# A change to a kernel

A Trainium2 kernel in raw Bass for eight cores. Each change is traced through the code before it is run; then its result is given, and at the end why.

## The inputs

From the reference program:

~~~python
D_MODEL = 1024
BATCH = 1
SEQ = 512
DEPTH = 1
BRANCH_WIDTH = D_MODEL // 2
A_DK = 64
A_DV = 2 * A_DK
A_HEADS = BRANCH_WIDTH // A_DV
A_QK = A_HEADS * 2 * A_DK
B_DK = 64
B_DV = 64
B_HEADS = BRANCH_WIDTH // B_DV
B_GROUPS = 2
B_HPG = B_HEADS // B_GROUPS
CMP_LEN = 32
CMP_STRIDE = 16
SLC_LEN = 64
SLC_TOPK = 16
WIN = 512
PHI_HIDDEN = 256
N_NSA_BRANCH = 3
C_WIDTH = BRANCH_WIDTH
C_WINDOWS = (2, 4, 8, 16)
C_GROUPS = len(C_WINDOWS)
C_GDIM = C_WIDTH // C_GROUPS
N_BRANCH = 3
Q_BLOCK = 128
EPS = 1e-6
NEG_INF = -1e30
BIG = 1e30
SPLIT_SIZES = (A_QK, A_QK, BRANCH_WIDTH, BRANCH_WIDTH,
               B_HEADS * B_DK, N_NSA_BRANCH * 2 * B_GROUPS * B_DK,
               B_HEADS * N_NSA_BRANCH, BRANCH_WIDTH,
               C_WIDTH, C_WIDTH,
               N_BRANCH * D_MODEL)
N_IN = sum(SPLIT_SIZES)
kernel_name = 'hybrid_diff_nsa_pool_block'
_drawn_inputs = setup_inputs
def setup_inputs(seed: int = 0) -> dict:
    key = jax.random.key(seed)
    ks = jax.random.split(key, 20)
    L, D = DEPTH, D_MODEL
    nrm = lambda k, shape, s: jax.random.normal(k, shape, jnp.float32) * s
    return {
        'x': nrm(ks[0], (BATCH, SEQ, D), 1.0),
        'norm_g': 1.0 + nrm(ks[1], (L, D), 0.1),
        'w_in': nrm(ks[2], (L, D, N_IN), D ** -0.5),
        'a_q_g': 1.0 + nrm(ks[3], (L, A_DK), 0.1),
        'a_k_g': 1.0 + nrm(ks[4], (L, A_DK), 0.1),
        'a_lam': nrm(ks[5], (L, 4, A_DK), 0.1),
        'a_subln_g': 1.0 + nrm(ks[6], (L, A_DV), 0.1),
        'b_q_g': 1.0 + nrm(ks[7], (L, B_DK), 0.1),
        'b_k_g': 1.0 + nrm(ks[8], (L, N_NSA_BRANCH, B_DK), 0.1),
        'b_cmp_pos': nrm(ks[9], (L, 2, CMP_LEN, B_DK), 0.1),
        'b_phi_w1': nrm(ks[10], (L, 2, CMP_LEN * B_DK, PHI_HIDDEN), (CMP_LEN * B_DK) ** -0.5),
        'b_phi_w2': nrm(ks[11], (L, 2, PHI_HIDDEN, B_DK), PHI_HIDDEN ** -0.5),
        'c_w': nrm(ks[12], (L, C_GROUPS, C_GDIM, C_GDIM), C_GDIM ** -0.5),
        'c_scale': 1.0 + nrm(ks[13], (L, C_WIDTH), 0.1),
        'w_branch': nrm(ks[14], (L, N_BRANCH, BRANCH_WIDTH, D), BRANCH_WIDTH ** -0.5),
        'w_out': nrm(ks[15], (L, D, D), D ** -0.5),
    }
def setup_inputs(seed=0):
    import zlib
    import numpy as np
    out = dict(_drawn_inputs(seed))
    spreads = {}
    factors = {'a_lam': 17.954, 'b_q_g': 8.0, 'b_k_g': 8.0, 'b_cmp_pos': 6.185, 'a_k_g': 2.889}
    for name, (base, spread) in spreads.items():
        noise = np.random.default_rng([zlib.crc32(name.encode()), seed]).standard_normal(out[name].shape)
        drawn = base * np.exp(spread * noise) if base else spread * noise
        out[name] = __import__('jax').numpy.asarray(drawn.astype(out[name].dtype))
    for name, factor in factors.items():
        out[name] = (out[name] * factor).astype(out[name].dtype)
    return out
~~~

## The kernel

This version passes the check below. Parts that the changes do not touch are left out, as marked.

~~~python
import math
from contextlib import ExitStack
import numpy as np
import concourse.bass as bass
from concourse import mybir
F32, F32R, BF16 = mybir.dt.float32, mybir.dt.float32r, mybir.dt.bfloat16
ALU, ACT, AX = mybir.AluOpType, mybir.ActivationFunctionType, mybir.AxisListType
P = 128
NCORES = 8
EPS, NEG = 1e-6, -1e30
G, HALO = 2, 16
CMP_STRIDE = 16
LAM_INIT = 0.8 - 0.6 * math.exp(-0.3 * 0)
WINDOWS = (2, 4, 8, 16)
STREAM = """sw.0 sw.1 bq.0 bq.1 ag.0 ag.1 aq.0 aq.1 cmp.0 bg.0 bg.1 cg.0 ak.0 cg.1 mg0.0 mg0.1 mg0.2 ak.1 mg0.3 ph.0 ph.1 ph.2 ph.3
    mg1.0 av.0 mg1.1 mg1.2 mg1.3 cu.0 av.1 cu.1 mg2.0 mg2.1 mg2.2 mg2.3 wb2.0 wb2.1 wb1.0 wb1.1 wb0.0 wb0.1 wo.0 wo.1 wo.2 wo.3""".split()
ITEM = 2048
SCHEDULE = """
    x 0, split sw 0, x 1, split sw 1, x 2, split sw 2, x 3, split sw 3, kv sw 0, x 4, x 5, split sw 4, kv sw 1, x 6, x 7, split sw 5,
    kv sw 2, ownh, ssq 0, ssum 0, split sw 6, kv sw 3, ssq 1, ssum 1, split sw 7, kv sw 4, consts, kv sw 5, own bq.0, sums,
    kv sw 6, osum, own bq.1, qs bq, kv sw 7, rdiag, kd sw 0, ks sw 0, own ag.0, qn bq, kd sw 1, ks sw 1, kn sw 0, bbg, kd sw 2, ks sw 2, kn sw 1,
    qtr bq, kd sw 3, ks sw 3, drain bbg, qtd bq, gates, own ag.1, kn sw 2, drain ag, split cmp 0, kn sw 3, own aq.0, gate ag, ktr sw 0, ktd sw 0,
    own aq.1, split cmp 1, qs aq, cmp 0, ktr sw 1, ktd sw 1, qn aq, split cmp 2, cmp 1, rrow, own bg.0, split cmp 3,
    sc 4, mx 4, cmp 2, split ak 0, ps 4, own bg.1, drain bg, qtr aq, qtd aq, cmp 3, split ak 1, pt 4, ptd 4, sc 5, mx 5, own cg.0,
    cmpd 0, cmpd 1, gate bg, split ak 2, ps 5, own cg.1, kv ak 0, drain cg, split ak 3, pt 5, ptd 5, sc 6, mx 6, xb 0, xb 1, gate cg, kv ak 1, ps 6,
    own mg0.0, pt 6, ptd 6, sc 7, mx 7, split ak 4, gtr bg, kv ak 2, ps 7, own mg0.1, own mg0.2, pt 7, ptd 7, split ak 5, sc 8, mx 8,
    kv ak 3, ps 8, own mg0.3, drain mg0, pv 0, drain pv0, split ak 6, own ph.0, pt 8, ptd 8, sc 9, mx 9, kv ak 4, ps 9, split ak 7,
    own ph.1, pt 9, ptd 9, sc 10, mx 10, kv ak 5, ps 10, own ph.2, pt 10, ptd 10, sc 11, mx 11, late, own ph.3, drain ph, split av 0, kv ak 6,
    ps 11, own mg1.0, htr, pt 11, ptd 11, split av 1, kv ak 7, phi2, kd ak 0, ks ak 0, own mg1.1, kd ak 1, ks ak 1,
    kd ak 2, kn ak 0, ks ak 2, pv 1, drain pv1, kd ak 3, kn ak 1, ks ak 3, split av 2, own mg1.2, kctr, kv av 0, kn ak 2, ktr ak 0, ktd ak 0,
    split av 3, kn ak 3, csc, kv av 1, cps, ktr ak 1, ktd ak 1, own mg1.3, drain mg1, split av 4, kv av 2, cpt, ktr ak 2, ktd ak 2,
    own cu.0, pv 2, drain pv2, split av 5, kv av 3, ktr ak 3, ktd ak 3, own cu.1, drain cu, split av 6, kv av 4, sc 0, mx 0, gtr cg, ps 0, pool,
    drain pool, split av 7, kv av 5, pt 0, ptd 0, sc 1, mx 1, cw, drain cw, ps 1, own mg2.0, kv av 6, pt 1, ptd 1, sc 2, mx 2, ps 2,
    own mg2.1, kv av 7, pt 2, ptd 2, sc 3, mx 3, ps 3, kd av 0, kd av 1, own mg2.2, kd av 2, kd av 3, own mg2.3, drain mg2, pt 3, ptd 3,
    own wb2.0, pva, own wb2.1, oas, merge 2, oan, own wb1.0, own wb1.1, otr, otd, merge 1,
    own wb0.0, merge0 0, own wb0.1, mtr 0, merge0 1, own wo.0, mtr 1, own wo.1, own wo.2, final 0, own wo.3, final 1
"""
NCONST = 8 + 1 + 32 + 4
def hybrid_trunk(nc, xc, wst, misc_in, late_in, xr_in, out):
    D, SEQ = xc.shape[1] // 512 * 128, 512
    NT, NK, Q, DK = SEQ // P, D // P, out.shape[0], 64
    QH = Q + HALO
    BW = D // 2
    AH = BW // (2 * DK)
    BH = BW // DK
    HPG = BH // G
    CP = SEQ // CMP_STRIDE
    NCMP = CP - 1
    CMP_LEN = 2 * CMP_STRIDE
    LP = CMP_LEN // 2
    HID, NH = 256, 2
    NG = 3 * HPG
    HB = BW // 2
    NSLOT, NUNIT = 7, 4
    UNIT = 512
    NROWS = 12 * DK
    def parse(text):
        return tuple(int(w) if w.isdigit() else w for w in text.split())
    steps = [parse(t) for t in SCHEDULE.split(",")]
    steps = [s if len(s) > 1 else s + (0,) for s in steps]
    def chunk_of(name):
        return name.split(".")[0]
    KV = ("sw", "cmp", "ak", "av")
    OWN = [n for n in STREAM if chunk_of(n) not in KV]
    assert OWN == [s[1] for s in steps if s[0] == "own"]
    SPLITS = [s[1:] for s in steps if s[0] == "split"]
    kv_steps = [s[1:] if s[0] == "kv" else ("cmp", s[1]) for s in steps if s[0] in ("kv", "cmp")]
    assert SPLITS == kv_steps
    kv_tiles = [(c, t) for c in KV for t in range(2 if c == "cmp" else NT)]
    LAST = {"sw": 7, "cmp": 3, "ak": 7, "av": 7}
    k_tiles = [("sw", t) for t in range(NT)] + [("ak", t) for t in range(NT)]
    chunks = []
    for s in steps:
        c = {"own": lambda: chunk_of(s[1]), "pv": lambda: f"pv{s[1]}"}.get(s[0], lambda: s[0])()
        if s[0] in ("own", "bbg", "pv", "pva", "pool", "cw") and c not in chunks:
            chunks.append(c)
    SMALL = [c for c in chunks if c in ("bbg", "pva", "pool", "cw") or c[:2] == "pv"]
    TANHS = [s[1] for s in steps if s[0] == "drain" and s[1] in ("ag", "bg", "cg", "ph")]
    MGS = [s[1] for s in steps if s[0] == "drain" and s[1][:2] == "mg"]
    def drains_dve():
        for s in steps:
            if s[0] == "qn":
                yield s[1]
            elif s[0] == "drain" and s[1] in ("ph", "cw", "pv0", "pv1", "pv2"):
                yield s[1]
            elif s[0] == "oan":
                yield "pva"
            elif s[0] == "merge":
                yield f"wb{s[1]}"
            elif s[0] == "merge0" and s[1] == 1:
                yield "wb0"
    DVE_DRAINED = list(drains_dve())
    sq_jobs = [("k",) + s[1:] if s[0] == "ks" else s for s in steps if s[0] in ("ks", "qs", "oas")]
    assert [j[1:] for j in sq_jobs if j[0] == "k"] == [s[1:] for s in steps if s[0] == "kd" and s[1] != "av"]
    assert [s[1:] for s in steps if s[0] == "kn"] == k_tiles
    TR_KINDS = ("osum", "sums", "rrow", "ktr", "qtr", "pt", "gtr", "otr", "htr", "phi2", "kctr", "cpt", "mtr")
    tr_jobs = [s for s in steps if s[0] in TR_KINDS]
# ... lines 98 to 101 left out
    units = [("A", h, h, h) for h in range(AH)] + [("S", a, AH + a, 0) for a in range(HPG)] + \
# ... lines 103 to 105 left out
    with ctx:
        def sem(name):
            return ctx.enter_context(nc.semaphore(name))
        def sb(name, shape, dt, c=ctx):
            return c.enter_context(nc.sbuf_tensor(name, shape, dt))
        ring = sb("ring", [P, NSLOT, ITEM], F32)
        kv_hi, kv_lo = sb("kv_hi", [P, NUNIT, UNIT], F32R), sb("kv_lo", [P, NUNIT, UNIT], F32R)
        early = ExitStack()
        KB_hi, KB_lo = sb("KB_hi", [P, 2, SEQ], F32R, early), sb("KB_lo", [P, 2, SEQ], F32R, early)
        early.close()
        early = ExitStack()
        late = sb("late_sb", [P, 4 * P + 4 * Q], F32, early)
        pT, oC, oBg = (sb(n, [P, 4, Q], F32, early) for n in ("pT", "oC", "oBg"))
        acc = sb("acc", [P, BW], F32, early)
        early.close()
        sb("all_of_KB", [P, 4 * SEQ], F32)
        early = ExitStack()
        kn = sb("kn", [P, NT * BW], F32, early)
        early.close()
        vA, vB = sb("vA", [P, NT, BW], F32), sb("vB", [P, NT, 2, P], F32)
        Q_hi, Q_lo = sb("Q_hi", [P, AH + HPG, P], F32R), sb("Q_lo", [P, AH + HPG, P], F32R)
        ho = sb("ho", [P, NK, QH], F32)
        Pr = sb("Pr", [P, 2, SEQ], F32)
        sqk = sb("sqk", [P, 2, BW], F32)
        rall = sb("rall", [P, SEQ], F32)
        S = [sb(f"S_{b}", [P, BW], F32) for b in range(3)]
        U = sb("U", [QH, BW], F32)
# ... lines 133 to 145 left out
        early = ExitStack()
        xall = sb("xall", [P, NK, SEQ], F32, early)
        early.close()
        T2 = sb("T2", [P, 2, G, SEQ], F32)
        X = sb("X", [P, LP, 2, G * CP], F32)
        early = ExitStack()
        WT = sb("WT", [P, AH, NT, Q], F32, early)
        early.close()
        PT = sb("PT", [P, NT, HPG, P], F32)
        early = ExitStack()
        misc = sb("misc_sb", [P, misc_in.shape[1]], F32, early)
# ... lines 157 to 161 left out
        early = ExitStack()
        xr, y_, mT = sb("xr_sb", [P, BW], F32, early), sb("y_", [P, BW], F32, early), sb("mT", [P, NK, Q], F32, early)
        oA = sb("oA", [P, 4, Q], F32, early)
        early.close()
        hT_hi, hT_lo = sb("hT_hi", [P, NK, SEQ], F32R), sb("hT_lo", [P, NK, SEQ], F32R)
        PS = ctx.enter_context(nc.psum_tensor("PS", [P, 8, 512], F32))
        B_OWN, B_SC, B_TR = 4, 6, 7
# ... lines 169 to 188 left out
        gcol, qp, pos, cs = cin[:, 0:NK], cin[:, NK:NK + 1], cin[:, NK + 1:NK + 1 + 2 * LP], cin[:, NK + 1 + 2 * LP:]
        cw, band = late[:, 0:4 * P], late[:, 4 * P:4 * P + 4 * Q]
        def col(a, n=1):
            return st[:, a:a + n]
        rt, ro, r80, mt, mo, m80, e2, e2o, hro = col(0, 4), col(4), col(5), col(6, 4), col(10), col(11), col(12, 4), col(16), col(17)
# ... lines 194 to 197 left out
        PARTS = [(0, 1), (1, 2), (2, 4), (4, 6), (6, 8)]
        def part(k):
            return [i for i, (a, b) in enumerate(PARTS) if a <= k < b][0]
# ... lines 201 to 204 left out
        misc_done, late_done, xr_done, stored = sem("misc_done"), sem("late_done"), sem("xr_done"), sem("stored")
        pool_consts, pool_first, dve_consts = sem("pool_consts"), sem("pool_first"), sem("dve_consts")
        hT_hi_done, hT_lo_done, hi_done, lo_done, used_kv = (sem(n) for n in ("hT_hi_done", "hT_lo_done", "hi_done", "lo_done", "used_kv"))
        ho_done, sqo_done, sso_done, mo_done, ro_done = (sem(n) for n in ("ho_done", "sqo_done", "sso_done", "mo_done", "ro_done"))
        sqx_done, ssum_done, mt_done, rt_done, diag_done, rrow_done = (sem(n) for n in (
            "sqx_done", "ssum_done", "mt_done", "rt_done", "diag_done", "rrow_done"))
        kv_made, k_copied, kn_done, va_done, t2_half, t2_done = (sem(n) for n in ("kv_made", "k_copied", "kn_done", "va_done", "t2_half", "t2_done"))
        sq_done, ss_done, rk_done = sem("sq_done"), sem("ss_done"), sem("rk_done")
        tr_made, tr_hi, tr_free = sem("tr_made"), sem("tr_hi"), sem("tr_free")
        used_own, small_made, dve_drained = sem("used_own"), sem("small_made"), sem("dve_drained")
# ... lines 215 to 222 left out
        def linker(eng, s):
            n = [0]
            def link(ins):
                n[0] += 1
                ins.then_inc(s, 1)
                eng.wait_ge(s, n[0])
            return link
        def slot_of(name):
            return STREAM.index(name) % NSLOT
        def wait_loaded(eng, name):
            n = STREAM.index(name)
            eng.wait_ge(ring_in[n % NSLOT], 16 * (n // NSLOT + (0 if n % NSLOT < 2 else 1)))
        def wait_own(eng, name):
            eng.wait_ge(used_own, OWN.index(name) + 1)
        def last_item(c):
            return [n for n in OWN if chunk_of(n) == c][-1]
        def wait_made(eng, c):
            if c in SMALL:
                eng.wait_ge(small_made, SMALL.index(c) + 1)
            else:
                wait_own(eng, last_item(c))
        TAIL_BANK = {"wb2": 2, "wb1": 3, "wb0": 0, "wo": 1}
        ALTERNATING = [c for c in chunks if c not in TAIL_BANK]
        def own_bank(c):
            if c in TAIL_BANK:
                return PS[:, TAIL_BANK[c], :]
            return PS[:, B_OWN + ALTERNATING.index(c) % 2, :]
        def wait_own_bank(eng, c):
            if c in TAIL_BANK:
                eng.wait_ge(va_done, NT)
            elif ALTERNATING.index(c) >= 2:
                wait_drained(eng, ALTERNATING[ALTERNATING.index(c) - 2])
        def half_bank(c, h):
            return (own_bank(c) if h == 0 else PS[:, B_OWN + (0 if c == "wb0" else 1), :])[:, 0:HB]
        def wait_drained(eng, c):
            if c in ("ag", "bg", "cg"):
                eng.wait_ge(th_made, TANHS.index(c) + 1)
            elif c in MGS:
                eng.wait_ge(mg_done, MGS.index(c) + 1)
            elif c == "cu":
                eng.wait_ge(u_done, 1)
            elif c == "bbg":
                eng.wait_ge(g3_tanh, 1)
            elif c == "pool":
                eng.wait_ge(pT_done, 1)
            else:
                eng.wait_ge(dve_drained, DVE_DRAINED.index(c) + 1)
        def raw_of(c, k):
            per = 4
            name = f"{c}.{k // per}"
            return name, ring[:, slot_of(name), (k % per) * UNIT:(k % per + 1) * UNIT]
        def unit(c, k):
            return SPLITS.index((c, k))
        def wait_unit_used(eng, u):
            c, k = SPLITS[u]
            if k == LAST[c]:
                eng.wait_ge(kv_made, kv_tiles.index((c, 1 if c == "cmp" else NT - 1)) + 1)
            else:
                eng.wait_ge(used_kv, len([1 for c_, k_ in SPLITS[:u + 1] if k_ != LAST[c_]]))
        def wait_kv_made(eng, c, t):
            eng.wait_ge(kv_made, kv_tiles.index((c, t)) + 1)
        def wait_kn(eng, c, t):
            eng.wait_ge(kn_done, k_tiles.index((c, t)) + 1)
        def wait_copied(eng, c, t):
            eng.wait_ge(k_copied, k_tiles.index((c, t)) + 1)
        def kn_of(c, t):
            n = BW if c == "ak" else HB
            return kn[:, t * n:(t + 1) * n]
        KV_ALL = len(kv_tiles)
        def wait_bank_free(eng, c, t):
            if c == "cmp" or (c == "ak" and t >= 2):
                wait_copied(eng, "sw", t)
            elif c == "ak":
                eng.wait_ge(t2_half, t + 1)
            elif c == "av":
                wait_copied(eng, "ak", t)
        tr_bank = PS[:, B_TR, :]
        def wait_tr_made(eng, job):
            eng.wait_ge(tr_made, tr_jobs.index(job) + 1)
        def wait_tr_free(eng, job):
            if tr_jobs.index(job):
                eng.wait_ge(tr_free, tr_jobs.index(job))
        def wait_tr_drained(eng, job):
            eng.wait_ge(tr_free, tr_jobs.index(job) + 1)
        def free_tr(ins):
            ins.then_inc(tr_free, 1)
        def wait_hi(eng, job):
            eng.wait_ge(tr_hi, hi_jobs.index(job) + 1)
        def halves(v):
            return v[:, 0:4 * Q].rearrange("p (j m q) -> p m j q", j=2, m=2)
        def four(v):
            return v.rearrange("p (m j) q -> p m j q", m=2)
        def bc(v, shape):
            while len(v.shape) < len(shape):
                v = v.unsqueeze(len(v.shape))
            return v.broadcast_to(shape)
        def blocks_of(eng, c):
            for g in range(G):
                b = T2[:, c, g, :]
                src = bass.AP(b.tensor, b.offset, [list(b.ap[0]), [2, LP], [CMP_STRIDE, NCMP]])
                ins = eng.tensor_tensor(X[:, :, c, g * CP:g * CP + NCMP], src,
                                        bc(pos[:, c * LP:(c + 1) * LP], [P, LP, NCMP]), ALU.add)
            return ins
        def store(eng, n, h):
            eng.dma_start(out[:, n * BW + h * HB:n * BW + (h + 1) * HB], acc[n * Q:(n + 1) * Q, h * HB:(h + 1) * HB]).then_inc(stored, 16)
        block = ctx.enter_context(nc.Block())
        @block.sync
        def _(sp):
            def x_part(i):
                a, b = PARTS[i]
                sp.dma_start(xall[:, a:b, :].rearrange("p k t -> p (k t)"), xc[:, NCONST + a * SEQ:NCONST + b * SEQ]).then_inc(x_in[i], 16)
            def sw_part(i):
                a, b = PARTS[i]
                r = slice((a % 4) * UNIT, (a % 4 + b - a) * UNIT)
                sp.dma_start(ring[:, a // 4, r], wst[a // 4, :, r]).then_inc(sw_in[i], 16)
# ... lines 338 to 341 left out
            for n, name in enumerate(STREAM):
                if n < 2:
                    continue
                if n >= NSLOT:
                    was = STREAM[n - NSLOT]
                    c = chunk_of(was)
                    if c in KV:
                        sp.wait_ge(lo_done, unit(c, 4 * int(was.split(".")[1]) + 3) + 1)
                    else:
                        wait_own(sp, was)
                sp.dma_start(ring[:, n % NSLOT, :], wst[n]).then_inc(ring_in[n % NSLOT], 16)
            for h in range(2):
                sp.wait_ge(out_done, h + 1)
                store(sp, 0, h)
            sp.wait_ge(stored, 16 * 4)
        @block.gpsimd
        def _(pool):
# ... lines 359 to 373 left out
            def power(dst, src, scale, add):
                link(pool.tensor_scalar(dst, src, scale, add, ALU.mult, ALU.add))
                return pool.tensor_tensor(dst, dst, half_pow[0:dst.shape[0], :].broadcast_to(list(dst.shape)), ALU.pow)
# ... lines 377 to 432 left out
        def _(act):
# ... lines 434 to 437 left out
            for step in steps:
# ... lines 439 to 468 left out
                elif kind == "kd":
                    t = step[2]
                    wait_kv_made(act, a, t)
                    bank = PS[:, t, :]
                    act.wait_ge(rt_done, 1)
                    if a == "av":
                        wait_tr_made(act, ("ktr", "ak", NT - 1))
                        if t == NT - 1:
                            act.dma_start(xr[:, :], xr_in).then_inc(xr_done, 16)
                        act.activation(vA[:, t, :], bank, ACT.Copy, scale=rt[:, t:t + 1]).then_inc(va_done, 1)
                        continue
                    j = sq_jobs.index(("k",) + step[1:])
                    parts = bank.rearrange("p (b v n) -> p b v n", b=2, v=2)
                    k_ = kn_of(a, t)
# ... lines 483 to 485 left out
                    else:
                        wait_tr_made(act, ("ktr", "sw", 1))
                        ins = act.activation(k_, bank, ACT.Copy)
                    ins.then_inc(k_copied, 1)
                    wait_copied(act, a, t)
                    if j >= 2:
                        act.wait_ge(ss_done, j - 1)
                    act.activation(sqk[:, j % 2, 0:k_.shape[1]], k_, ACT.Square).then_inc(sq_done, 1)
                elif kind == "qs":
                    wait_made(act, a)
                    j = sq_jobs.index(step)
                    if j >= 2:
                        act.wait_ge(ss_done, j - 1)
                    act.activation(sqk[:, j % 2, 0:HB], own_bank(a)[:, 0:HB], ACT.Square).then_inc(sq_done, 1)
                elif kind == "oas":
                    wait_made(act, "pva")
                    j = sq_jobs.index(step)
                    if j >= 2:
                        act.wait_ge(ss_done, j - 1)
                    act.activation(sqk[:, j % 2, 0:HB], own_bank("pva")[:, 0:HB], ACT.Square).then_inc(sq_done, 1)
                elif kind == "ktd":
                    job = ("ktr",) + step[1:]
                    wait_tr_made(act, job)
                    t = step[2]
                    if a == "ak":
                        act.activation(KA_hi[:, :, t * P:(t + 1) * P], tr_bank.rearrange("p (b s) -> p b s", b=AH), ACT.Copy).then_inc(tr_hi, 1)
                    else:
                        act.activation(KB_hi[:, :, 2 * t * P:2 * (t + 1) * P].rearrange("p b (t s) -> p t b s", t=2),
# ... lines 514 to 564 left out
                elif kind == "ptd":
                    job = ("pt", a)
                    wait_tr_made(act, job)
                    if units[a][0] == "A":
                        if a == 0:
                            wait_made(act, "pv1")
                        free_tr(act.activation(WT[:, a, :, :], tr_bank[:, 0:NT * Q].rearrange("p (k q) -> p k q", k=NT), ACT.Copy))
                    else:
                        if units[a][0] == "W":
                            wait_made(act, "pv0")
                        free_tr(act.activation(PT[:, :, units[a][1], :], tr_bank.rearrange("p (k q) -> p k q", k=NT), ACT.Copy))
# ... lines 576 to 625 left out
        def _(dve):
            link = linker(dve, dve_link)
            def low(dst, src, hi):
                return dve.tensor_tensor(dst, src, hi.bitcast(F32), ALU.subtract)
            for step in steps:
# ... lines 631 to 731 left out
                    src = halves(tr_bank)
                    low(four(Q_lo[0:Q, u0:u0 + 4, 0:Q]), src[0:Q], four(Q_hi[0:Q, u0:u0 + 4, 0:Q]))
                    free_tr(low(four(Q_lo[Q:2 * Q, u0:u0 + 4, Q:2 * Q]), src[Q:2 * Q], four(Q_hi[Q:2 * Q, u0:u0 + 4, Q:2 * Q])))
                elif kind == "gates":
                    v = G3[:, :, :].rearrange("p a j -> p (a j)")
                    dve.wait_ge(g3_tanh, 1)
                    link(dve.tensor_scalar(v, v, 1.0, 0.5, ALU.add, ALU.mult))
# ... lines 739 to 787 left out
                elif kind == "oan":
                    j = sq_jobs.index(("oas", 0))
                    dve.wait_ge(rk_done, j + 1)
                    t = y_[:, 0:HB]
                    dve.wait_ge(kv_made, KV_ALL)
                    link(dve.tensor_tensor(t.rearrange("p (h d) -> p h d", h=2), own_bank("pva")[:, 0:HB].rearrange("p (h d) -> p h d", h=2),
                                           bc(rk[:, j % 4, 0:2], [P, 2, 2 * DK]), ALU.mult))
                    dve.sem_inc(dve_drained, 1)
                    link(dve.tensor_tensor(zag[:, :], zag[:, :], t, ALU.mult))
# ... lines 797 to 846 left out
                    link(dve.scalar_tensor_tensor(y_[:, h], S[0][:, h], 1.0, half_bank("wb0", a), ALU.add, ALU.mult))
# ... lines 848 to 856 left out
                    dve.tensor_tensor(acc[:, h], half_bank("wo", a), xr[:, h], ALU.add).then_inc(out_done, 1)
        @block.tensor
        def _(pe):
            pe.wait_ge(pool_consts, 1)
            def rows_(n):
                return slice(n * Q, (n + 1) * Q)
            def own_piece(name):
# ... lines 864 to 892 left out
                    for k in range(4 * i, 4 * i + 4):
                        o = (k % 4) * BW
                        ins = pe.matmul(bank[0:QH, :], ho[:, k, :], w[:, o:o + BW], start=k == 0, stop=k == NK - 1)
                elif c in ("wb1", "wb2"):
                    for k in range(2 * i, 2 * i + 2):
                        for n in range(2):
                            o = (k % 2) * D + n * BW
# ... lines 900 to 932 left out
            def small_bank(c):
                wait_own_bank(pe, c)
                return own_bank(c)
            def three(o, s, m, start, stop):
                pe.matmul(o, s[0], m[0], start=start, stop=False)
                pe.matmul(o, s[0], m[1], start=False, stop=False)
                return pe.matmul(o, s[1], m[0], start=False, stop=stop)
            def transposes(step, views):
                wait_tr_free(pe, step)
                for i, v in enumerate(views):
                    n = v.shape[0]
                    ins = pe.transpose(tr_bank[0:v.shape[1], i * n:(i + 1) * n], v, ident[0:n, 0:n])
                ins.then_inc(tr_made, 1)
            def blocks(z, n):
                return [z[:, i * P:(i + 1) * P] for i in range(n)]
            for step in steps:
# ... lines 949 to 1050 left out
                elif kind == "pv":
# ... lines 1052 to 1058 left out
                    else:
                        wait_tr_drained(pe, ("cpt", 0))
                        for g in range(G):
                            ins = pe.matmul(bank[rows_(g), 0:HB].rearrange("p (a q) -> p a q", a=HPG), Vrep[:, rows_(g)],
                                            PTc[:, :, rows_(g)], start=True, stop=True)
                    ins.then_inc(small_made, 1)
                elif kind == "pva":
                    bank = small_bank("pva")
                    wait_tr_drained(pe, ("pt", AH - 1))
                    pe.wait_ge(va_done, NT)
                    for j in range(2):
                        for t in range(NT):
                            for m in range(2):
                                h = 2 * m + j
                                ins = pe.matmul(bank[rows_(m), j * P:(j + 1) * P], WT[:, h, t, :], vA[:, t, h * P:(h + 1) * P],
                                                start=t == 0, stop=t == NT - 1)
                    ins.then_inc(small_made, 1)
                elif kind == "pool":
                    bank = small_bank("pool")
                    pe.wait_ge(u_done, 1)
# ... lines 1079 to 1111 left out
def by_k(w, per):
    k, n = w.shape[0] // P, w.shape[1]
    return w.reshape(k // per, per, P, n).transpose(0, 2, 1, 3).reshape(k // per, P, per * n)
def kernel(x, norm_g, w_in, a_q_g, a_k_g, a_lam, a_subln_g, b_q_g, b_k_g, b_cmp_pos, b_phi_w1, b_phi_w2, c_w, c_scale,
           w_branch, w_out):
    from concourse.bass_utils import run_bass_kernel_spmd
    S, D = x.shape[1:]
    q, bw, dk = S // NCORES, D // 2, 64
# ... lines 1120 to 1124 left out
    def pairs(v):
        return v.reshape(-1, G, bw // (dk * G), dk).transpose(0, 2, 1, 3).reshape(-1, bw)
    widths["bq"], widths["bg"] = pairs(widths["bq"]), pairs(widths["bg"])
    bank = {n: by_k(widths[n], 8 if n == "cmp" else 4) for n in ("aq", "ak", "av", "ag", "bq", "cmp", "sw", "bg", "cu", "cg")}
# ... lines 1129 to 1133 left out
    wst = np.stack([bank[n.split(".")[0]][int(n.split(".")[1])] for n in STREAM])
    def columns(v):
        return v.reshape(D // P, P, -1).transpose(1, 0, 2).reshape(P, -1)
    xT = x[0].T
    padded = np.concatenate([np.zeros((D, HALO), x.dtype), xT], axis=1)
    rows = np.concatenate([v.reshape(-1) for v in (a_q_g, a_k_g, b_q_g, b_k_g, a_subln_g, a_lam)])
    w2 = b_phi_w2[0].reshape(2, 2, P, dk).transpose(2, 0, 1, 3).reshape(P, -1)
    wst = np.ascontiguousarray(wst)
    maps = []
    for c in range(NCORES):
        t = np.arange(c * q, (c + 1) * q)
        band = np.zeros((P, 4, q), np.float32)
# ... lines 1146 to 1149 left out
        maps.append({"xc": np.concatenate([norm_g[0].reshape(D // P, P).T, np.tile(t, 2)[:, None],
# ... lines 1151 to 1153 left out
                     "misc": np.concatenate([columns(padded[:, c * q:c * q + q + HALO]), columns(widths["bbg"]),
                                             np.broadcast_to(rows, (P, rows.size)), w2], axis=1),
                     "late": np.concatenate([c_w[0].transpose(1, 0, 2).reshape(P, -1), band.reshape(P, -1)], axis=1),
                     "xr": np.ascontiguousarray(x[0, c * q:(c + 1) * q].reshape(q, 2, bw).transpose(1, 0, 2).reshape(P, bw))})
    nc = bass.Bass("TRN2", target_bir_lowering=False)
    names = ["xc", "wst", "misc", "late", "xr"]
    args = [nc.dram_tensor(n, list(maps[0][n].shape), F32, kind="ExternalInput").ap() for n in names]
    args.append(nc.dram_tensor("out", [q, D], F32, kind="ExternalOutput").ap())
    hybrid_trunk(nc, *args)
# ... lines 1163 to 1165 left out
~~~

## The check

Each version is built for the chip and then run in the instruction-level simulator with its race detector on. The run must end, and the outputs must be finite and agree with the reference within bounds. A version can fail by a data race, a semaphore race, a deadlock, NaN or inf, wrong values, a read of memory that it has not written, or a refusal by the build. The simulator fills memory that was never written with NaN and refuses most reads of bytes that still belong to an earlier tile. The race detector takes semaphore waits and drains, with what follows from them, as order. Queue order serves between TensorE's matmuls and transposes, except in the row-tile case below; on another engine it does not order a compute instruction's write after an earlier compute instruction's read, whatever the distance. It also counts as data races, when nothing orders them, two engines on one PSUM bank and 32-partition quadrant, reads included; two matmuls from different row tiles of one tiling mode into one bank and quadrant; and two Pool instructions in which different Q7 cores both read or both write the same 16 partitions, the cores being counted from each operand's start partition. A wait on an engine's compute instruction covers its earlier compute instructions. Most reads of SBUF or PSUM bytes last written under another tensor's name are refused, padding included.

## Change 1, to the kernel above

~~~diff
--- before.py
+++ after.py
@@ -13,11 +13,11 @@
 LAM_INIT = 0.8 - 0.6 * math.exp(-0.3 * 0)
 WINDOWS = (2, 4, 8, 16)
 STREAM = """sw.0 sw.1 bq.0 bq.1 ag.0 ag.1 aq.0 aq.1 cmp.0 bg.0 bg.1 cg.0 ak.0 cg.1 mg0.0 mg0.1 mg0.2 ak.1 mg0.3 ph.0 ph.1 ph.2 ph.3
-    mg1.0 av.0 mg1.1 mg1.2 mg1.3 cu.0 av.1 cu.1 mg2.0 mg2.1 mg2.2 mg2.3 wb2.0 wb2.1 wb1.0 wb1.1 wb0.0 wb0.1 wo.0 wo.1 wo.2 wo.3""".split()
+    mg1.0 mg1.1 mg1.2 mg1.3 cu.0 cu.1 mg2.0 mg2.1 mg2.2 mg2.3 wb2.0 wb2.1 av.0 av.1 wb1.0 wb1.1 wb0.0 wb0.1 wo.0 wo.1 wo.2 wo.3""".split()
 ITEM = 2048
 SCHEDULE = """
     x 0, split sw 0, x 1, split sw 1, x 2, split sw 2, x 3, split sw 3, kv sw 0, x 4, x 5, split sw 4, kv sw 1, x 6, x 7, split sw 5,
-    kv sw 2, ownh, ssq 0, ssum 0, split sw 6, kv sw 3, ssq 1, ssum 1, split sw 7, kv sw 4, consts, kv sw 5, own bq.0, sums,
+    kv sw 2, ssq 0, ssum 0, split sw 6, kv sw 3, ssq 1, ssum 1, split sw 7, kv sw 4, ownh, kv sw 5, consts, own bq.0, sums,
     kv sw 6, osum, own bq.1, qs bq, kv sw 7, rdiag, kd sw 0, ks sw 0, own ag.0, qn bq, kd sw 1, ks sw 1, kn sw 0, bbg, kd sw 2, ks sw 2, kn sw 1,
     qtr bq, kd sw 3, ks sw 3, drain bbg, qtd bq, gates, own ag.1, kn sw 2, drain ag, split cmp 0, kn sw 3, own aq.0, gate ag, ktr sw 0, ktd sw 0,
     own aq.1, split cmp 1, qs aq, cmp 0, ktr sw 1, ktd sw 1, qn aq, split cmp 2, cmp 1, rrow, own bg.0, split cmp 3,
@@ -25,18 +25,19 @@
     cmpd 0, cmpd 1, gate bg, split ak 2, ps 5, own cg.1, kv ak 0, drain cg, split ak 3, pt 5, ptd 5, sc 6, mx 6, xb 0, xb 1, gate cg, kv ak 1, ps 6,
     own mg0.0, pt 6, ptd 6, sc 7, mx 7, split ak 4, gtr bg, kv ak 2, ps 7, own mg0.1, own mg0.2, pt 7, ptd 7, split ak 5, sc 8, mx 8,
     kv ak 3, ps 8, own mg0.3, drain mg0, pv 0, drain pv0, split ak 6, own ph.0, pt 8, ptd 8, sc 9, mx 9, kv ak 4, ps 9, split ak 7,
-    own ph.1, pt 9, ptd 9, sc 10, mx 10, kv ak 5, ps 10, own ph.2, pt 10, ptd 10, sc 11, mx 11, late, own ph.3, drain ph, split av 0, kv ak 6,
-    ps 11, own mg1.0, htr, pt 11, ptd 11, split av 1, kv ak 7, phi2, kd ak 0, ks ak 0, own mg1.1, kd ak 1, ks ak 1,
-    kd ak 2, kn ak 0, ks ak 2, pv 1, drain pv1, kd ak 3, kn ak 1, ks ak 3, split av 2, own mg1.2, kctr, kv av 0, kn ak 2, ktr ak 0, ktd ak 0,
-    split av 3, kn ak 3, csc, kv av 1, cps, ktr ak 1, ktd ak 1, own mg1.3, drain mg1, split av 4, kv av 2, cpt, ktr ak 2, ktd ak 2,
-    own cu.0, pv 2, drain pv2, split av 5, kv av 3, ktr ak 3, ktd ak 3, own cu.1, drain cu, split av 6, kv av 4, sc 0, mx 0, gtr cg, ps 0, pool,
-    drain pool, split av 7, kv av 5, pt 0, ptd 0, sc 1, mx 1, cw, drain cw, ps 1, own mg2.0, kv av 6, pt 1, ptd 1, sc 2, mx 2, ps 2,
-    own mg2.1, kv av 7, pt 2, ptd 2, sc 3, mx 3, ps 3, kd av 0, kd av 1, own mg2.2, kd av 2, kd av 3, own mg2.3, drain mg2, pt 3, ptd 3,
-    own wb2.0, pva, own wb2.1, oas, merge 2, oan, own wb1.0, own wb1.1, otr, otd, merge 1,
+    own ph.1, pt 9, ptd 9, sc 10, mx 10, kv ak 5, ps 10, own ph.2, pt 10, ptd 10, sc 11, mx 11, late, own ph.3, drain ph, kv ak 6,
+    ps 11, own mg1.0, htr, pt 11, ptd 11, kv ak 7, phi2, kd ak 0, ks ak 0, own mg1.1, kd ak 1, ks ak 1,
+    kd ak 2, kn ak 0, ks ak 2, pv 1, drain pv1, kd ak 3, kn ak 1, ks ak 3, own mg1.2, xn, kctr, kn ak 2, ktr ak 0, ktd ak 0,
+    kn ak 3, own mg1.3, drain mg1, csc, ktr ak 1, ktd ak 1, own cu.0, cps, ktr ak 2, ktd ak 2, own cu.1, drain cu, cpt,
+    ktr ak 3, ktd ak 3, pv 2, drain pv2, own mg2.0, sc 0, mx 0, gtr cg, ps 0, pool,
+    drain pool, pt 0, ptd 0, sc 1, mx 1, cw, drain cw, ps 1, own mg2.1, pt 1, ptd 1, sc 2, mx 2, ps 2,
+    own mg2.2, pt 2, ptd 2, sc 3, mx 3, ps 3, own mg2.3, drain mg2, own wb2.0, pt 3, ptd 3, own wb2.1, merge 2,
+    wx 0, wxd 0, wx 1, wxd 1, wx 2, wxd 2, wx 3, wxd 3, wx 4, wxd 4, wx 5, wxd 5, wx 6, wxd 6, wx 7, wxd 7,
+    own av.0, own av.1, oas, oan, own wb1.0, own wb1.1, otr, otd, merge 1,
     own wb0.0, merge0 0, own wb0.1, mtr 0, merge0 1, own wo.0, mtr 1, own wo.1, own wo.2, final 0, own wo.3, final 1
 """
 NCONST = 8 + 1 + 32 + 4
-def hybrid_trunk(nc, xc, wst, misc_in, late_in, xr_in, out):
+def hybrid_trunk(nc, xc, wst, misc_in, late_in, xr_in, xn_in, out):
     D, SEQ = xc.shape[1] // 512 * 128, 512
     NT, NK, Q, DK = SEQ // P, D // P, out.shape[0], 64
     QH = Q + HALO
@@ -60,21 +61,21 @@
     steps = [s if len(s) > 1 else s + (0,) for s in steps]
     def chunk_of(name):
         return name.split(".")[0]
-    KV = ("sw", "cmp", "ak", "av")
+    KV = ("sw", "cmp", "ak")
     OWN = [n for n in STREAM if chunk_of(n) not in KV]
     assert OWN == [s[1] for s in steps if s[0] == "own"]
     SPLITS = [s[1:] for s in steps if s[0] == "split"]
     kv_steps = [s[1:] if s[0] == "kv" else ("cmp", s[1]) for s in steps if s[0] in ("kv", "cmp")]
     assert SPLITS == kv_steps
     kv_tiles = [(c, t) for c in KV for t in range(2 if c == "cmp" else NT)]
-    LAST = {"sw": 7, "cmp": 3, "ak": 7, "av": 7}
+    LAST = {"sw": 7, "cmp": 3, "ak": 7}
     k_tiles = [("sw", t) for t in range(NT)] + [("ak", t) for t in range(NT)]
     chunks = []
     for s in steps:
         c = {"own": lambda: chunk_of(s[1]), "pv": lambda: f"pv{s[1]}"}.get(s[0], lambda: s[0])()
-        if s[0] in ("own", "bbg", "pv", "pva", "pool", "cw") and c not in chunks:
+        if s[0] in ("own", "bbg", "pv", "pool", "cw") and c not in chunks:
             chunks.append(c)
-    SMALL = [c for c in chunks if c in ("bbg", "pva", "pool", "cw") or c[:2] == "pv"]
+    SMALL = [c for c in chunks if c in ("bbg", "pool", "cw") or c[:2] == "pv"]
     TANHS = [s[1] for s in steps if s[0] == "drain" and s[1] in ("ag", "bg", "cg", "ph")]
     MGS = [s[1] for s in steps if s[0] == "drain" and s[1][:2] == "mg"]
     def drains_dve():
@@ -84,14 +85,14 @@
             elif s[0] == "drain" and s[1] in ("ph", "cw", "pv0", "pv1", "pv2"):
                 yield s[1]
             elif s[0] == "oan":
-                yield "pva"
+                yield "av"
             elif s[0] == "merge":
                 yield f"wb{s[1]}"
             elif s[0] == "merge0" and s[1] == 1:
                 yield "wb0"
     DVE_DRAINED = list(drains_dve())
     sq_jobs = [("k",) + s[1:] if s[0] == "ks" else s for s in steps if s[0] in ("ks", "qs", "oas")]
-    assert [j[1:] for j in sq_jobs if j[0] == "k"] == [s[1:] for s in steps if s[0] == "kd" and s[1] != "av"]
+    assert [j[1:] for j in sq_jobs if j[0] == "k"] == [s[1:] for s in steps if s[0] == "kd"]
     assert [s[1:] for s in steps if s[0] == "kn"] == k_tiles
     TR_KINDS = ("osum", "sums", "rrow", "ktr", "qtr", "pt", "gtr", "otr", "htr", "phi2", "kctr", "cpt", "mtr")
     tr_jobs = [s for s in steps if s[0] in TR_KINDS]
@@ -119,10 +120,8 @@
         acc = sb("acc", [P, BW], F32, early)
         early.close()
         sb("all_of_KB", [P, 4 * SEQ], F32)
-        early = ExitStack()
-        kn = sb("kn", [P, NT * BW], F32, early)
-        early.close()
-        vA, vB = sb("vA", [P, NT, BW], F32), sb("vB", [P, NT, 2, P], F32)
+        kn = sb("kn", [P, NT * BW], F32)
+        vB = sb("vB", [P, NT, 2, P], F32)
         Q_hi, Q_lo = sb("Q_hi", [P, AH + HPG, P], F32R), sb("Q_lo", [P, AH + HPG, P], F32R)
         ho = sb("ho", [P, NK, QH], F32)
         Pr = sb("Pr", [P, 2, SEQ], F32)
@@ -149,7 +148,7 @@
         T2 = sb("T2", [P, 2, G, SEQ], F32)
         X = sb("X", [P, LP, 2, G * CP], F32)
         early = ExitStack()
-        WT = sb("WT", [P, AH, NT, Q], F32, early)
+        WT = sb("WT", [P, NT, AH, Q], F32, early)
         early.close()
         PT = sb("PT", [P, NT, HPG, P], F32)
         early = ExitStack()
@@ -162,6 +161,7 @@
         early = ExitStack()
         xr, y_, mT = sb("xr_sb", [P, BW], F32, early), sb("y_", [P, BW], F32, early), sb("mT", [P, NK, Q], F32, early)
         oA = sb("oA", [P, 4, Q], F32, early)
+        xn, PHT = sb("xn_sb", [P, NT, D], F32, early), sb("PHT", [P, NK, AH, Q], F32, early)
         early.close()
         hT_hi, hT_lo = sb("hT_hi", [P, NK, SEQ], F32R), sb("hT_lo", [P, NK, SEQ], F32R)
         PS = ctx.enter_context(nc.psum_tensor("PS", [P, 8, 512], F32))
@@ -208,7 +208,8 @@
         ho_done, sqo_done, sso_done, mo_done, ro_done = (sem(n) for n in ("ho_done", "sqo_done", "sso_done", "mo_done", "ro_done"))
         sqx_done, ssum_done, mt_done, rt_done, diag_done, rrow_done = (sem(n) for n in (
             "sqx_done", "ssum_done", "mt_done", "rt_done", "diag_done", "rrow_done"))
-        kv_made, k_copied, kn_done, va_done, t2_half, t2_done = (sem(n) for n in ("kv_made", "k_copied", "kn_done", "va_done", "t2_half", "t2_done"))
+        kv_made, k_copied, kn_done, t2_half, t2_done = (sem(n) for n in ("kv_made", "k_copied", "kn_done", "t2_half", "t2_done"))
+        xn_done, wx_made, wx_drained = sem("xn_done"), sem("wx_made"), sem("wx_drained")
         sq_done, ss_done, rk_done = sem("sq_done"), sem("ss_done"), sem("rk_done")
         tr_made, tr_hi, tr_free = sem("tr_made"), sem("tr_hi"), sem("tr_free")
         used_own, small_made, dve_drained = sem("used_own"), sem("small_made"), sem("dve_drained")
@@ -241,7 +242,7 @@
                 eng.wait_ge(small_made, SMALL.index(c) + 1)
             else:
                 wait_own(eng, last_item(c))
-        TAIL_BANK = {"wb2": 2, "wb1": 3, "wb0": 0, "wo": 1}
+        TAIL_BANK = {"wb1": 3, "wb0": 0, "wo": 1}
         ALTERNATING = [c for c in chunks if c not in TAIL_BANK]
         def own_bank(c):
             if c in TAIL_BANK:
@@ -249,7 +250,7 @@
             return PS[:, B_OWN + ALTERNATING.index(c) % 2, :]
         def wait_own_bank(eng, c):
             if c in TAIL_BANK:
-                eng.wait_ge(va_done, NT)
+                eng.wait_ge(wx_drained, NK)
             elif ALTERNATING.index(c) >= 2:
                 wait_drained(eng, ALTERNATING[ALTERNATING.index(c) - 2])
         def half_bank(c, h):
@@ -294,8 +295,10 @@
                 wait_copied(eng, "sw", t)
             elif c == "ak":
                 eng.wait_ge(t2_half, t + 1)
-            elif c == "av":
-                wait_copied(eng, "ak", t)
+        WX_ORDER = [s[1] for s in steps if s[0] == "wx"]
+        assert WX_ORDER == [s[1] for s in steps if s[0] == "wxd"] == [0, 1, 2, 3, 4, 5, 6, 7]
+        def wx_bank(k):
+            return PS[:, k % 4, (k // 4) * AH * Q:(k // 4 + 1) * AH * Q]
         tr_bank = PS[:, B_TR, :]
         def wait_tr_made(eng, job):
             eng.wait_ge(tr_made, tr_jobs.index(job) + 1)
@@ -347,6 +350,8 @@
                     c = chunk_of(was)
                     if c in KV:
                         sp.wait_ge(lo_done, unit(c, 4 * int(was.split(".")[1]) + 3) + 1)
+                    elif c == "av":
+                        wait_own(sp, "av.1")
                     else:
                         wait_own(sp, was)
                 sp.dma_start(ring[:, n % NSLOT, :], wst[n]).then_inc(ring_in[n % NSLOT], 16)
@@ -471,12 +476,6 @@
                     wait_kv_made(act, a, t)
                     bank = PS[:, t, :]
                     act.wait_ge(rt_done, 1)
-                    if a == "av":
-                        wait_tr_made(act, ("ktr", "ak", NT - 1))
-                        if t == NT - 1:
-                            act.dma_start(xr[:, :], xr_in).then_inc(xr_done, 16)
-                        act.activation(vA[:, t, :], bank, ACT.Copy, scale=rt[:, t:t + 1]).then_inc(va_done, 1)
-                        continue
                     j = sq_jobs.index(("k",) + step[1:])
                     parts = bank.rearrange("p (b v n) -> p b v n", b=2, v=2)
                     k_ = kn_of(a, t)
@@ -491,6 +490,14 @@
                     if j >= 2:
                         act.wait_ge(ss_done, j - 1)
                     act.activation(sqk[:, j % 2, 0:k_.shape[1]], k_, ACT.Square).then_inc(sq_done, 1)
+                elif kind == "xn":
+                    act.wait_ge(kv_made, KV_ALL)
+                    for h in range(2):
+                        act.dma_start(xn[:, 2 * h:2 * h + 2, :].rearrange("p t d -> p (t d)"), xn_in[h]).then_inc(xn_done, 16)
+                    act.dma_start(xr[:, :], xr_in).then_inc(xr_done, 16)
+                elif kind == "wxd":
+                    act.wait_ge(wx_made, a + 1)
+                    act.activation(PHT[:, a, :, :].rearrange("p h q -> p (h q)"), wx_bank(a), ACT.Copy, scale=gcol[:, a:a + 1]).then_inc(wx_drained, 1)
                 elif kind == "qs":
                     wait_made(act, a)
                     j = sq_jobs.index(step)
@@ -498,11 +505,11 @@
                         act.wait_ge(ss_done, j - 1)
                     act.activation(sqk[:, j % 2, 0:HB], own_bank(a)[:, 0:HB], ACT.Square).then_inc(sq_done, 1)
                 elif kind == "oas":
-                    wait_made(act, "pva")
+                    wait_made(act, "av")
                     j = sq_jobs.index(step)
                     if j >= 2:
                         act.wait_ge(ss_done, j - 1)
-                    act.activation(sqk[:, j % 2, 0:HB], own_bank("pva")[:, 0:HB], ACT.Square).then_inc(sq_done, 1)
+                    act.activation(sqk[:, j % 2, 0:HB], own_bank("av")[:, 0:HB], ACT.Square).then_inc(sq_done, 1)
                 elif kind == "ktd":
                     job = ("ktr",) + step[1:]
                     wait_tr_made(act, job)
@@ -565,11 +572,7 @@
                 elif kind == "ptd":
                     job = ("pt", a)
                     wait_tr_made(act, job)
-                    if units[a][0] == "A":
-                        if a == 0:
-                            wait_made(act, "pv1")
-                        free_tr(act.activation(WT[:, a, :, :], tr_bank[:, 0:NT * Q].rearrange("p (k q) -> p k q", k=NT), ACT.Copy))
-                    else:
+                    if units[a][0] != "A":
                         if units[a][0] == "W":
                             wait_made(act, "pv0")
                         free_tr(act.activation(PT[:, :, units[a][1], :], tr_bank.rearrange("p (k q) -> p k q", k=NT), ACT.Copy))
@@ -732,6 +735,11 @@
                     src = halves(tr_bank)
                     low(four(Q_lo[0:Q, u0:u0 + 4, 0:Q]), src[0:Q], four(Q_hi[0:Q, u0:u0 + 4, 0:Q]))
                     free_tr(low(four(Q_lo[Q:2 * Q, u0:u0 + 4, Q:2 * Q]), src[Q:2 * Q], four(Q_hi[Q:2 * Q, u0:u0 + 4, Q:2 * Q])))
+                elif kind == "ptd" and units[a][0] == "A":
+                    wait_tr_made(dve, ("pt", a))
+                    if a == 0:
+                        wait_made(dve, "pv1")
+                    free_tr(dve.tensor_tensor(WT[:, :, a, :], tr_bank[:, 0:NT * Q].rearrange("p (k q) -> p k q", k=NT), bc(rt, [P, NT, Q]), ALU.mult))
                 elif kind == "gates":
                     v = G3[:, :, :].rearrange("p a j -> p (a j)")
                     dve.wait_ge(g3_tanh, 1)
@@ -790,7 +798,7 @@
                     dve.wait_ge(rk_done, j + 1)
                     t = y_[:, 0:HB]
                     dve.wait_ge(kv_made, KV_ALL)
-                    link(dve.tensor_tensor(t.rearrange("p (h d) -> p h d", h=2), own_bank("pva")[:, 0:HB].rearrange("p (h d) -> p h d", h=2),
+                    link(dve.tensor_tensor(t.rearrange("p (h d) -> p h d", h=2), own_bank("av")[:, 0:HB].rearrange("p (h d) -> p h d", h=2),
                                            bc(rk[:, j % 4, 0:2], [P, 2, 2 * DK]), ALU.mult))
                     dve.sem_inc(dve_drained, 1)
                     link(dve.tensor_tensor(zag[:, :], zag[:, :], t, ALU.mult))
@@ -893,6 +901,15 @@
                     for k in range(4 * i, 4 * i + 4):
                         o = (k % 4) * BW
                         ins = pe.matmul(bank[0:QH, :], ho[:, k, :], w[:, o:o + BW], start=k == 0, stop=k == NK - 1)
+                elif c == "av":
+                    wait_loaded(pe, "av.1")
+                    pe.wait_ge(wx_drained, NK)
+                    for k in range(NK):
+                        wk = ring[:, slot_of(f"av.{k // 4}"), :]
+                        for m in range(2):
+                            h = 2 * m + i
+                            o = (k % 4) * BW + h * P
+                            ins = pe.matmul(bank[rows_(m), i * P:(i + 1) * P], PHT[:, k, h, :], wk[:, o:o + P], start=k == 0, stop=k == NK - 1)
                 elif c in ("wb1", "wb2"):
                     for k in range(2 * i, 2 * i + 2):
                         for n in range(2):
@@ -1062,17 +1079,18 @@
                             ins = pe.matmul(bank[rows_(g), 0:HB].rearrange("p (a q) -> p a q", a=HPG), Vrep[:, rows_(g)],
                                             PTc[:, :, rows_(g)], start=True, stop=True)
                     ins.then_inc(small_made, 1)
-                elif kind == "pva":
-                    bank = small_bank("pva")
-                    wait_tr_drained(pe, ("pt", AH - 1))
-                    pe.wait_ge(va_done, NT)
-                    for j in range(2):
-                        for t in range(NT):
-                            for m in range(2):
-                                h = 2 * m + j
-                                ins = pe.matmul(bank[rows_(m), j * P:(j + 1) * P], WT[:, h, t, :], vA[:, t, h * P:(h + 1) * P],
-                                                start=t == 0, stop=t == NT - 1)
-                    ins.then_inc(small_made, 1)
+                elif kind == "wx":
+                    if a == 0:
+                        pe.wait_ge(xn_done, 32)
+                        wait_tr_drained(pe, ("pt", AH - 1))
+                    if a < 4:
+                        wait_copied(pe, "ak", a)
+                    else:
+                        pe.wait_ge(wx_drained, a - 3)
+                    for t in range(NT):
+                        ins = pe.matmul(wx_bank(a), xn[:, t, a * P:(a + 1) * P], WT[:, t, :, :].rearrange("p h q -> p (h q)"),
+                                        start=t == 0, stop=t == NT - 1)
+                    ins.then_inc(wx_made, 1)
                 elif kind == "pool":
                     bank = small_bank("pool")
                     pe.wait_ge(u_done, 1)
@@ -1139,6 +1157,7 @@
     rows = np.concatenate([v.reshape(-1) for v in (a_q_g, a_k_g, b_q_g, b_k_g, a_subln_g, a_lam)])
     w2 = b_phi_w2[0].reshape(2, 2, P, dk).transpose(2, 0, 1, 3).reshape(P, -1)
     wst = np.ascontiguousarray(wst)
+    xn = np.ascontiguousarray(x[0].reshape(2, 2, P, D).transpose(0, 2, 1, 3).reshape(2, P, 2 * D))
     maps = []
     for c in range(NCORES):
         t = np.arange(c * q, (c + 1) * q)
@@ -1154,9 +1173,10 @@
                      "misc": np.concatenate([columns(padded[:, c * q:c * q + q + HALO]), columns(widths["bbg"]),
                                              np.broadcast_to(rows, (P, rows.size)), w2], axis=1),
                      "late": np.concatenate([c_w[0].transpose(1, 0, 2).reshape(P, -1), band.reshape(P, -1)], axis=1),
-                     "xr": np.ascontiguousarray(x[0, c * q:(c + 1) * q].reshape(q, 2, bw).transpose(1, 0, 2).reshape(P, bw))})
+                     "xr": np.ascontiguousarray(x[0, c * q:(c + 1) * q].reshape(q, 2, bw).transpose(1, 0, 2).reshape(P, bw)),
+                     "xn": xn})
     nc = bass.Bass("TRN2", target_bir_lowering=False)
-    names = ["xc", "wst", "misc", "late", "xr"]
+    names = ["xc", "wst", "misc", "late", "xr", "xn"]
     args = [nc.dram_tensor(n, list(maps[0][n].shape), F32, kind="ExternalInput").ap() for n in names]
     args.append(nc.dram_tensor("out", [q, D], F32, kind="ExternalOutput").ap())
     hybrid_trunk(nc, *args)
~~~

### Trace

1. Inventory, in diff order.
- STREAM: `av.0 av.1` move behind `wb2.1`. SCHEDULE: `ownh` and `consts` move; the `av` splits, kv and kd steps go; `xn`, `wx`/`wxd` 0..7 and `own av.*` arrive; `pva` goes; `own mg2.0` moves in front of `pool` and `cw`.
- KV, LAST, chunks, SMALL and `drains_dve` lose the old `av`/`pva`; `av` becomes an own chunk.
- SBUF: `kn` becomes permanent, `vA` goes, WT becomes [P, NT, AH, Q], and xn and PHT join the tensors under hT.
- Semaphores: `va_done` goes; `xn_done`, `wx_made`, `wx_drained` arrive.
- `wb2` leaves TAIL_BANK; tail banks wait on `wx_drained`. `wx_bank` uses banks 0..3.
- SP gains an `av` slot wait. ACT gains `xn` and `wxd`; ACT's A-unit `ptd` moves to DVE with `rt`. `oas`/`oan` read bank `av`.
- PE gains the `av` piece and `wx`, and loses `pva`. The host adds `xn`.

2. Build assertions. STREAM without sw, cmp and ak ends mg1.0-3, cu.0-1, mg2.0-3, wb2.0-1, av.0-1, wb1, wb0, wo. The `own` steps give the same list. `SPLITS == kv_steps` loses eight av entries on each side. These close.

3. Ring. Indices are mg2.0 = 29, wb2.0 = 33, av.0 = 35, av.1 = 36, wo.1 = 42, wo.2 = 43. av.0 has slot 0 and av.1 has slot 1. Both `av` pieces read both slots, since head `h = 2 * m + i` runs over k 0..7. wo.1 (slot 0) and wo.2 (slot 1) overwrite them, and the new `wait_own(sp, "av.1")` covers both. It closes.

4. Space. Under hT (2 x 16 KiB): xr 2, y_ 2, mT 2, oA 1, xn 16, PHT 8, total 31 KiB against 32. It fits without growth. The old overlay held the 8 KiB `kn` and an 8 KiB `vA` beside it; making `kn` permanent does not exceed that pair.

5. Are hT's readers finished when xn is loaded? ACT runs `act.wait_ge(kv_made, KV_ALL)` with KV_ALL = 4 + 2 + 4 = 10. The last increment comes with ak tile 3, after the K projection matmuls. PE then waits for `xn_done` 32 = 2 x 16, the full count of both DMAs. It closes for the printed accesses.

6. WT on DVE. `WT[:, :, a, :]` is [P, 4, 64]; the input is the PSUM view [P, 4, 64] and an SBUF broadcast of `rt`, so there is one PSUM tensor input. PT's bytes are read by pv0 and pv1; `wait_made(dve, "pv1")` at a = 0 covers them. `rt` reaches DVE in order: ACT waits for `rt_done` before `k_copied`, and the ktr, score and pt chain follows from that. Its increment of `tr_free` takes the place of ACT's. It closes.

7. wx by hand. a = 0: bank 0, columns 0:256, after `wait_copied(pe, "ak", 0)`; lhsT [128 tokens, 128 features], rhs [128, 256], over t = 0..3. a = 4: bank 0, columns 256:512, after `wx_drained >= 1`, so the start flag clears bits of a group already drained, and ACT's read of bank 0 is over. a = 7 waits for 4, which frees bank 3. Drains carry `gcol` for feature block a, which matches g·x with rt folded into the weights. The algebra and the banks close. The placement of `cin` is in lines left out.

8. Own banks. ALTERNATING is the order of first appearance, and `own_bank` gives bank 4 + index % 2. From the new SCHEDULE: bq 0, ag 1, bbg 2, aq 3, bg 4, cg 5, mg0 6, pv0 7, ph 8, mg1 9, pv1 10, cu 11, pv2 12, mg2 13, pool 14, cw 15, wb2 16, av 17. The old list had pool 13, cw 14, mg2 15, pva 16. So does the earlier `own mg2.0` put another chunk between its pieces on the same bank?

9. The new order is `own mg2.0, sc 0, mx 0, gtr cg, ps 0, pool, drain pool, pt 0, ptd 0, sc 1, mx 1, cw, drain cw, ps 1, own mg2.1, ... own mg2.3, drain mg2`. mg2 has bank 4 + 1 = 5 and stays open over four pieces. pool has bank 4 and waits for pv2 (12), whose drain comes before `own mg2.0`; that is fine. cw is 15, also bank 5.

10. cw's wait. `small_bank(c)` calls `wait_own_bank(pe, c)`; cw is not in TAIL_BANK and 15 >= 2, so it runs `wait_drained(eng, ALTERNATING[13])`, that is mg2. `wait_drained` for a name in MGS is `eng.wait_ge(mg_done, MGS.index(c) + 1)`: mg0 1, mg1 2, mg2 3. The third increment belongs to `drain mg2`, and a drain of the chunk needs its last piece, `own mg2.3`, through `wait_made`.

11. PE emits one stream in step order. It stands at cw waiting for `mg_done >= 3`, while own mg2.1, mg2.2 and mg2.3 are behind that wait. `used_own` cannot reach mg2.3, so the drain cannot happen. The cycle is PE cw -> drain mg2 -> own mg2.3 -> PE cw.

12. Could another line open it? The body of `cw` on PE is in lines left out; `pool`, printed next to it, takes `small_bank("pool")`, and cw is in SMALL with the same bank rule. If cw skipped the wait, its write to bank 5 with a start flag would clear the open mg2 group's bits, which is wrong as well. In the old order mg2 (15) began only after cw (14), and pool waited for cu (11), drained before it. The other interleavings hold: bbg (2) inside ag (1), pv1 (10) inside mg1 (9), each on the other parity and waiting for an earlier drained chunk.

13. Later places. wb2 (16, bank 4) waits for pool, and av (17, bank 5) waits for cw; both would be fine if reached. `wb1`, `wb0` and `wo` wait for `wx_drained` 8, available before them.

14. Weighing. The moves of values, the ring and the overlay of xn are ordered. The one fault is certain on every schedule: the `cw` step waits for mg2, whose remaining pieces are queued behind it. The forecast is a deadlock, with a small allowance for the unseen cw body.

Verdict before the run: it deadlocks (chance of passing: 4 in 100).

### Result

The version deadlocked.

~~~text
DeadlockException: Deadlock detected!
simulate(): machine quiescent with 5 timeline(s) still parked — deadlock:
  Core 0: PE waits for ACT, ACT waits for PE.
  Core 0: PE is stuck at I-1770 (EventSemaphore, just before kernel.py:1105): mg_done (Sem160) is 2 and must be >= 3. ACT I-569 (Activation, kernel.py:548) would add 1, but comes 9 instructions after I-560, where ACT is stuck.
  Core 0: ACT is stuck at I-560 (EventSemaphore, just before kernel.py:565): tr_made (Sem152) is 26 and must be >= 27. PE I-1786 (Matmult, kernel.py:1061) would add 1, but comes 16 instructions after I-1770, where PE is stuck; 5 more instructions would add to it.
  Core 0: DVE is stuck at I-927 (EventSemaphore, just before kernel.py:773): small_made (Sem156) is 5 and must be >= 6. PE I-1775 (Matmult, kernel.py:1105) would add 1, but comes 5 instructions after I-1770, where PE is stuck.
  Core 0: SP is stuck at I-122 (EventSemaphore, just before kernel.py:357): used_own (Sem155) is 25 and must be >= 26. PE I-1780 (Matmult, kernel.py:948) would add 1, but comes 10 instructions after I-1770, where PE is stuck; 14 more instructions would add to it.
  Core 0: PL is stuck at I-271 (EventSemaphore, just before kernel.py:380): ss_done (Sem150) is 10 and must be >= 11. DVE I-968 (TensorReduce, kernel.py:795) would add 1, but comes 41 instructions after I-927, where DVE is stuck.
~~~

## Trying a fix

Steps 9-11 found this fault: PE I-1770 is cw's wait for mg_done 3 with mg_done at 2; SP's used_own 26 is own mg2.1 and DVE's small_made 6 is cw itself, both behind it. A repair must give mg2 and cw opposite parities; starting mg2 between pool and cw does.

~~~diff
--- before.py
+++ after.py
@@ -30,6 +30,6 @@
     kd ak 2, kn ak 0, ks ak 2, pv 1, drain pv1, kd ak 3, kn ak 1, ks ak 3, own mg1.2, xn, kctr, kn ak 2, ktr ak 0, ktd ak 0,
     kn ak 3, own mg1.3, drain mg1, csc, ktr ak 1, ktd ak 1, own cu.0, cps, ktr ak 2, ktd ak 2, own cu.1, drain cu, cpt,
-    ktr ak 3, ktd ak 3, pv 2, drain pv2, own mg2.0, sc 0, mx 0, gtr cg, ps 0, pool,
-    drain pool, pt 0, ptd 0, sc 1, mx 1, cw, drain cw, ps 1, own mg2.1, pt 1, ptd 1, sc 2, mx 2, ps 2,
+    ktr ak 3, ktd ak 3, pv 2, drain pv2, sc 0, mx 0, gtr cg, ps 0, pool,
+    drain pool, own mg2.0, pt 0, ptd 0, sc 1, mx 1, cw, drain cw, ps 1, own mg2.1, pt 1, ptd 1, sc 2, mx 2, ps 2,
     own mg2.2, pt 2, ptd 2, sc 3, mx 3, ps 3, own mg2.3, drain mg2, own wb2.0, pt 3, ptd 3, own wb2.1, merge 2,
     wx 0, wxd 0, wx 1, wxd 1, wx 2, wxd 2, wx 3, wxd 3, wx 4, wxd 4, wx 5, wxd 5, wx 6, wxd 6, wx 7, wxd 7,
~~~

The order becomes pool 13 in bank 5, mg2 14 in bank 4, cw 15 in bank 5. Pool waits for cu, mg2 for pv2 and cw for pool, all drained earlier. Then wb2 waits for mg2, whose drain precedes it, and av for cw. The own order and SBUF total stay unchanged. The wx, av and merge tail has not run yet; a hidden overlay race, or gcol lost from cin, is the main risk. Chance of passing: 73 in 100.

The patched version passed the check.

The run confirms that the schedule move clears the deadlock and that the new tail passes; the patched version was not run on a chip. It cures the fault, giving up `own mg2.0` in front of `sc 0` and `pool`. The try's "A repair must give mg2 and cw opposite parities" is too strong: with `cw` and `drain cw` moved behind `drain mg2`, mg2 would stay 13 and cw 15, both on bank 5, yet the wait of `cw` could be met (not run). What has to go is a `cw` that waits for mg2 while standing between mg2's pieces.

## Why change 1 failed

The rule comes from `own_bank` and `wait_own_bank`: an alternating chunk uses bank 4 + index % 2 and waits until the chunk two places earlier is drained. A chunk placed between another's pieces may not wait for that other chunk. Before the change, `pool` and `cw` both came before `own mg2.0`, so mg2 was not open.

A chip would hang too (not run): the waits can never be met, the unsatisfiable semaphore waits that the Trainium skill's hang page lists.

The trace in hindsight. Steps 8 to 11 hold. The message and the passing run bear them out.

Step 4 is false in "an 8 KiB `vA` beside it": `early.close()` comes before `vA` is allocated, so `vA` lay over `kn`. With the 4 KiB `vB` that is 12 KiB before and 12 KiB after, so the finding of no growth stands.

Step 12 rested on the left-out body of `cw`; the message settles that it waits. Its alternative, a write clearing mg2's bits, was not run. The patched version leaves the lines behind steps 3 to 7 as change 1 wrote them and passes, `cin` placement and the `wx` tail included.

To carry over. When a schedule edit moves a chunk's first piece and banks alternate by order of first appearance, renumber the chunks and check that none inserted between a chunk's pieces waits for that chunk's own drain.
